# A change to a kernel

A Trainium2 kernel in raw Bass. Each change is traced through the code before it is run; then its result is given, and at the end why.

## The inputs

From the reference program:

~~~python
D_MODEL = 1024
BATCH = 1
SEQ = 512
DEPTH = 2
GRID_W = 64
CTX_LEN = 256
MIX_W = D_MODEL
DA_HEAD_DIM = 64
DA_W = MIX_W // 2
DA_HEADS = DA_W // (2 * DA_HEAD_DIM)
FN_W = MIX_W - DA_W
FN_GROUPS = 4
FN_GW = FN_W // FN_GROUPS
Q_BLOCK = 128
ROPE_THETA = 10000.0
ROPE_AXIS_DIM = DA_HEAD_DIM // 2
HY_FILTER_EMB = 33
HY_FILTER_HIDDEN = 64
HY_DECAY_TARGET = 1e-2
HY_FAST_DECAY = 0.3
HY_SLOW_DECAY = 1.5
FFN_HIDDEN = ((8 * D_MODEL // 3 + 127) // 128) * 128
N_MOD = 6
LN_EPS = 1e-5
F32 = jnp.float32
N_MIXERS = 2
N_HEADS = 8
HEAD_DIM = D_MODEL // N_HEADS
CHUNK = 64
N_GROUPS = 4
EXPERTS_PER_GROUP = 8
N_EXPERTS = N_GROUPS * EXPERTS_PER_GROUP
TOP_K = 2
D_EXPERT = D_MODEL // 2
MOE_BLOCK = 128
EPS = 1e-6
_drawn_inputs = setup_inputs
def setup_inputs(seed=0):
    out = dict(first_inputs(seed))
    for name, value in second_inputs(seed + 1).items():
        if name != "x":
            out[name + "_2"] = value
    return out
def setup_inputs(seed=0):
    import zlib
    import numpy as np
    out = dict(_drawn_inputs(seed))
    spreads = {}
    factors = {'ffn_conv_b': 3.782,
     'da_lam_q2': 2.94,
     'da_subln_g': 8.0,
     'hy_conv_b': 3.182,
     'hy_f_b1': 3.11,
     'hy_f_freq': 4.501,
     'ctx_2': 3.297,
     'c_ctx_2': 4.459,
     'onorm_a_2': 3.862}
    for name, (base, spread) in spreads.items():
        noise = np.random.default_rng([zlib.crc32(name.encode()), seed]).standard_normal(out[name].shape)
        drawn = base * np.exp(spread * noise) if base else spread * noise
        out[name] = jnp.asarray(drawn.astype(out[name].dtype))
    for name, factor in factors.items():
        out[name] = (out[name] * factor).astype(out[name].dtype)
    return out
~~~

## The kernel

This version passes the check below. Parts that the changes do not touch are left out, as marked.

~~~python
import math
from contextlib import ExitStack
import numpy as np
import concourse.bass as bass
from concourse import mybir
F32 = mybir.dt.float32
F32R = mybir.dt.float32r
I32 = mybir.dt.int32
U32 = mybir.dt.uint32
ALU = mybir.AluOpType
ACT = mybir.ActivationFunctionType
AX = mybir.AxisListType
ds = bass.ds
P = 128
D = 1024
KD = D // P
T = 512
# ... lines 18 to 21 left out
ALPHA = (2 * DEPTH) ** 0.25
LN_EPS, RMS_EPS = 1e-5, 1e-6
HEADS = 4
DHEADS = 8
NT = T // P
NTC = TC // P
NTA = NT + NTC
KEYS = TC + T
SLOTS = 4
SLOT = KD * 512
EXPERTS, GROUPS, PER_GROUP = 32, 4, 8
BLOCKS = 2 * T // P + EXPERTS
GRID_W = 64
HID = 64
LAM_INIT = 0.8 - 0.6
_VECTORS = (
    [(f"mod_b{i}", 48) for i in range(2)]
    + [(f"{n}{i}", 8) for n in ("ln1_g", "ln1_b", "ln2_g", "ln2_b") for i in range(2)]
    + [(f"ffn_conv_w{i}{t}", 44) for i in range(2) for t in range(3)]
    + [(f"ffn_conv_b{i}", 44) for i in range(2)]
    + [("da_subln_g", 1)]
    + [(f"hy_conv_w{t}", 24) for t in range(3)] + [("hy_conv_b", 24), ("hy_d", 8)]
    + [(f"ada_b{i}", 48) for i in range(2)]
    + [(f"{n}{i}", 8) for n in ("norm_mix", "norm_ffn") for i in range(2)]
    + [(f"conv_a{t}", 24) for t in range(3)] + [("onorm_a", 1)]
    + [(f"conv_b{t}", 8) for t in range(3)] + [("final_norm", 8)]
    + [(n, 8) for n in ("c", "c_ctx", "c_2", "c_ctx_2")]
)
PAR = {}
_at = 0
for _n, _k in _VECTORS:
    PAR[_n] = (_at, _k)
    _at += _k
NPAR = _at
_CONST_COLS = {}
def _const_layout():
    at = 0
    for name, n in (("ident", P), ("ones", P), ("one_over_d", P), ("one_over_p", P), ("swap", P),
                    ("cum_f", P), ("cum_b", P), ("before", P), ("eps", 4),
                    ("iota", 64), ("iota_neg", 8)):
        _CONST_COLS[name] = (at, n)
        at += n
    return at
NCONST = _const_layout()
def _constants():
    c = np.zeros((P, NCONST), np.float32)
    def put(name, v):
        a, n = _CONST_COLS[name]
        c[:, a:a + n] = v
    j, i = np.arange(P)[:, None], np.arange(P)[None, :]
    put("ident", j == i)
    put("ones", 1.0)
    put("one_over_d", 1.0 / D)
    put("one_over_p", 1.0 / P)
    put("swap", i == (j ^ 16))
    put("cum_f", j <= i)
    put("cum_b", j >= i)
    put("before", j < i)
    put("eps", np.array([LN_EPS, RMS_EPS, 1.0, 0.0]))
    put("iota", np.arange(64)[None, :])
    levels = []
    for s in (1, 2, 4, 8, 16, 32, 64):
        same = (j // (2 * s)) == (i // (2 * s))
        levels.append(same & ((i // s) % 2 == 1) & ((j // s) % 2 == 0))
    levels += [m.T for m in levels]
    masks = -np.stack(levels, 1).reshape(P, 14 * P).astype(np.float32)
    p = np.arange(P)
    inv = np.float32(10000.0) ** (-np.arange(0, 32, 2, dtype=np.float32) / np.float32(32))
    tok = np.arange(T)
    pos = np.where(((p % 64) // 32 == 0)[:, None], (tok // GRID_W)[None, :], (tok % GRID_W)[None, :])
    ang = pos.astype(np.float32) * inv.astype(np.float32)[p % 16][:, None]
    sign = np.where(p % 32 < 16, -1.0, 1.0)[:, None]
    rope = np.concatenate([np.cos(ang), sign * np.sin(ang)], 1).astype(np.float32)
    a = 2 * np.pi * (np.outer(np.arange(P), np.arange(P)) % P) / P
    cs = np.concatenate([np.cos(a), np.sin(a)], 1) / math.sqrt(T * P)
    a = 2 * np.pi * (np.outer(np.arange(T), np.arange(T)) % T) / T
    fl = np.stack([np.cos(a), -np.sin(a)]).reshape(2, NT, P, T).transpose(2, 0, 1, 3).reshape(P, -1)
    ph = 2 * np.pi * (np.outer(2 * np.arange(T) + 1, np.arange(T)) % (4 * T)) / (4 * T)
    order = np.concatenate([np.arange(T // 2), T - 1 - np.arange(T // 2)])
    ph = ph[order]
# ... lines 102 to 108 stand in the diff
    fw = (fb * w).astype(np.float32)
    z = np.concatenate([t, np.cos(fw), -np.sin(fw)], -1).T
    deltas = np.abs(np.linspace(math.log(1e-2) / 1.5, math.log(1e-2) / 0.3, D, dtype=np.float32))
    decay = np.exp(-t * deltas).reshape(2, P, 2, D).transpose(1, 2, 0, 3).reshape(P, -1)
    out = {"const": c, "masks": masks, "rope": rope, "fm_cs": cs, "fm_l": fl, "hy_fwd": fwd, "hy_pair": pair,
           "hy_back": back, "hy_z": z, "hy_decay": decay}
    return {k: np.ascontiguousarray(v, dtype=np.float32) for k, v in out.items()}
class Core:
    def __init__(self, nc, d, stack):
        self.nc, self.d = nc, d
        self.stack = stack
        parts = (("fixed", 0, RING0), ("ring", RING0, W0), ("work", W0, ARENA))
        with ExitStack() as names:
            self.typed = {n: names.enter_context(nc.sbuf_tensor(n + "_rounded", [P, b - a], F32R)) for n, a, b in parts}
        self.areas = [(a, b, stack.enter_context(nc.sbuf_tensor(n, [P, b - a], F32))) for n, a, b in parts]
        self.ps = stack.enter_context(nc.psum_tensor("psum", [P, 8, 512], F32))
        self.kept = {}
        self.stage_end = self.sem("stage_end")
        self.slab_in = [self.sem(f"slab_in{i}") for i in range(SLOTS)]
        self.slab_out = [self.sem(f"slab_out{i}") for i in range(SLOTS)]
        self.slabs = []
        self.arrivals = [0] * SLOTS
        self.norms = self.centred = 0
        self.x = self.view(X0, KD, T)
        self.h = self.view(H0, KD, T)
        self.hc = self.view(HC0, KD, TC)
    def shared(self, name, n):
        if name not in self.kept:
            self.kept[name] = [self.sem(name), 0]
        s, base = self.kept[name]
        self.kept[name][1] += n
        return s, base
    def sem(self, name):
        return self.stack.enter_context(self.nc.semaphore(name))
    def columns(self, at, n):
        for a, b, area in self.areas:
            if a <= at and at + n <= b:
                return area[:, at - a:at - a + n]
    def view(self, at, *dims):
        n = int(np.prod(dims))
        v = self.columns(at, n)
        if len(dims) == 1:
            return v
        names = "abcde"[:len(dims)]
        return v.rearrange(f"p ({' '.join(names)}) -> p {' '.join(names)}", **dict(zip(names[:-1], dims[:-1])))
    def rounded(self, v):
        return bass.AP(tensor=self.typed[v.tensor.name], offset=v.offset, ap=v.ap)
    def score(self, half):
        return self.ps.rearrange("p b n -> p (b n)")[:, 1024 * half:1024 * half + KEYS]
    def pair(self, bank, n):
        return self.ps.rearrange("p b n -> p (b n)")[:, 512 * bank:512 * bank + n]
    def const(self, name):
        a, n = _CONST_COLS[name]
        return self.columns(CONST0 + a, n)
    def eps(self, i):
        a = CONST0 + _CONST_COLS["eps"][0] + i
        return self.columns(a, 1)
    def par(self, name, m=0):
        a = PAR0 + PAR[name][0] + m
        return self.columns(a, 1)
    def pars(self, name):
        a, n = PAR[name]
        return self.columns(PAR0 + a, n)
    def ada(self, layer, what, m):
        a = ADA0 + 64 * layer + 8 * what + m
        return self.columns(a, 1)
    def slab(self, *loads):
        n = len(self.slabs)
        self.arrivals[n % SLOTS] += 16 * len(loads)
        self.slabs.append((loads, self.arrivals[n % SLOTS]))
        return n
    def slot(self, n, *dims):
        return self.view(RING0 + (n % SLOTS) * SLOT, *dims)
    def arrived(self, eng, n):
        eng.wait_ge(self.slab_in[n % SLOTS], self.slabs[n][1])
    def load_slab(self, sp, n):
        if n >= SLOTS:
            sp.wait_ge(self.slab_out[n % SLOTS], n // SLOTS)
        for (off, dims), src in self.slabs[n][0]:
            sp.dma_start(self.view(RING0 + (n % SLOTS) * SLOT + off, *dims), src)\
# ... lines 189 to 196 left out
HC0 = H0 + KD * T
RING0 = HC0 + KD * TC
# ... lines 199 to 237 left out
class Modulation(Stage):
    def __init__(self, core, layer, w, bias, cond, cond_ctx, acc=None, slabs=(0, 12)):
# ... lines 240 to 255 left out
    def vector_slab(self, dve, s):
# ... lines 257 to 265 left out
        for cond, acc in pairs:
            dve.tensor_scalar(acc, w[:, 0, :], c.par(cond, 0), None, ALU.mult)
        for k in range(1, KD):
            dve.drain()
            for cond, acc in pairs:
                ins = dve.scalar_tensor_tensor(out=acc, in0=w[:, k, :], scalar=c.par(cond, k), in1=acc,
# ... lines 272 to 313 left out
class Norm(Stage):
    def __init__(self, core, src, dst, tokens, centre, scale, shift, scratch=None, after=None):
# ... lines 316 to 319 left out
        self.after, self.next = after, None
# ... lines 321 to 330 left out
        self.bank = 1 if centre else 0
# ... lines 332 to 344 left out
        ins = pe.matmul(self.c.ps[:, 0, 0:self.t], self.c.const("one_over_d"), self.src[:, k, :],
                        start=(k == 0), stop=(k == KD - 1))
# ... lines 347 to 350 left out
        ins = pe.matmul(self.c.ps[:, self.bank, 0:self.t], self.c.const("one_over_d"),
                        self.c.view(self.scratch + 512 * k, self.t), start=(k == 0), stop=(k == KD - 1))
# ... lines 353 to 364 left out
    def vector(self, dve):
        c, t = self.c, self.t
        if self.centre:
            dve.wait_ge(self.pe, self.mean_done)
            for k in range(KD):
                dve.tensor_tensor(self.dst[:, k, :], self.src[:, k, :], c.ps[:, 0, 0:t], ALU.subtract)\
# ... lines 371 to 418 left out
def low(c, eng, v, v_high):
    return eng.tensor_tensor(c.rounded(v), v, c.rounded(v_high), ALU.subtract)
def three(c, pe, out, w_high, w_low, x_high, x_low, start, stop):
    for i, (w, x) in enumerate(((w_high, x_high), (w_high, x_low), (w_low, x_high))):
        ins = pe.matmul(out, c.rounded(w), c.rounded(x), start=(start and i == 0), stop=(stop and i == 2))
    return ins
class Parts:
    def __init__(self, core, src, src_high, count, units):
# ... lines 427 to 431 left out
        self.made, self.made0 = core.shared("parts_high", count)
# ... lines 433 to 435 left out
    def open_high(self, act, first, second):
        high(self.c, act, self.unit_high(0), first).then_inc(self.made, 1)
        high(self.c, act, self.unit_high(1), second).then_inc(self.made, 1)
# ... lines 439 to 441 left out
    def open_low(self, dve, first):
        dve.wait_ge(self.made, self.made0 + 1)
# ... lines 444 to 448 left out
    def make_high(self, act, u, w, full, done):
        if full:
            act.wait_ge(full, done)
        high(self.c, act, self.unit_high(u), w).then_inc(self.made, 1)
    def make_low(self, pool, u, w):
        pool.wait_ge(self.made, self.made0 + u + 1)
# ... lines 455 to 538 left out
A_ROPE = A_F + 4 * T
# ... lines 540 to 548 left out
class AttentionIn(Stage):
    BESIDE = [2, 5, 8, 12, 14, 17, 19, 20]
    def __init__(self, core, side):
# ... lines 552 to 560 left out
        self.rope_in, self.swapped, self.table = core.sem("rope_in"), core.sem("rope_swapped"), core.sem("rope_table")
# ... lines 562 to 619 left out
    def gpsimd(self, pool):
        for u in range(1, 16):
            w, w_high = self.unit(u), self.unit_high(u)
            pool.wait_ge(self.parts.made, self.parts.made0 + u + 1)
            low(self.c, pool, w, w_high).then_inc(self.parts.low, 1)
    def scalar(self, act):
        c = self.c
        act.dma_start(c.view(A_ROPE, 2 * T), c.d["rope"]).then_inc(self.table, 16)
# ... lines 628 to 630 left out
        for u in range(2, 16):
# ... lines 632 to 635 left out
            high(c, act, self.unit_high(u), self.unit(u)).then_inc(self.parts.made, 1)
    def vector(self, dve):
        c = self.c
        cos, sin = c.view(A_ROPE, T), c.view(A_ROPE + T, T)
        dve.wait_ge(self.table, 16)
        def rotate(r):
# ... lines 642 to 645 left out
            dve.tensor_tensor(tmp, c.ps[:, 4 + r % 2, :], sin, ALU.mult)
            dve.tensor_tensor(dst, c.view(A_RAW + 512 * (r % 2), T), cos, ALU.mult)
# ... lines 648 to 669 left out
A_RAW_OUT = HC0
class Attention(Stage):
# ... lines 672 to 702 left out
        cols = ((slice(512, KEYS), slice(0, 512)), (slice(0, KEYS - 512), slice(KEYS - 512, KEYS)))[half][wide]
# ... lines 704 to 717 left out
        for half in range(2):
# ... lines 719 to 723 left out
        for half in range(2):
# ... lines 725 to 727 left out
    def probabilities(self, dve, i):
# ... lines 729 to 737 left out
        dve.scalar_tensor_tensor(out=e1, in0=e1, scalar=sm[:, 0:1], in1=e2, op0=ALU.mult, op1=ALU.subtract)
# ... lines 739 to 790 left out
    def vector(self, dve):
# ... lines 792 to 794 left out
        dve.tensor_scalar(self.gain, self.c.par("da_subln_g"), 1.0 - LAM_INIT, None, ALU.mult)
# ... lines 796 to 798 left out
        dve.tensor_tensor(self.lamc, self.lame[:, 0:1], self.lame[:, 1:2], ALU.subtract)
# ... lines 800 to 872 left out
class FfnIn(Stage):
# ... lines 874 to 918 left out
    def scalar(self, act):
# ... lines 920 to 926 left out
        for j, (s, q) in enumerate(self.tiles):
# ... lines 928 to 935 left out
            act.activation(buf, c.ps[:, j % 7, :], ACT.Identity, scale=c.par(f"ffn_conv_w{i}1", m),
                           bias=c.par(f"ffn_conv_b{i}", m)).then_inc(self.centre, 1)
# ... lines 938 to 942 left out
    def vector(self, dve):
# ... lines 944 to 947 left out
        for j, (s, q) in enumerate(self.tiles):
# ... lines 949 to 951 left out
            ins = conv3(dve, buf, c.ps[:, j % 7, :], c.par(f"ffn_conv_w{i}0", m), c.par(f"ffn_conv_w{i}2", m), T)
# ... lines 953 to 965 left out
class FfnOut(Stage):
    def __init__(self, core, i, gate):
# ... lines 968 to 975 left out
        self.made, self.made0 = core.shared("parts_high", NF)
# ... lines 977 to 1001 left out
    def scalar(self, act):
        c = self.c
        for kt in range(NF):
# ... lines 1005 to 1008 left out
            high(c, act, self.row_high(kt), self.row(kt)).then_inc(self.made, 1)
# ... lines 1010 to 1012 left out
    def vector(self, dve):
        c = self.c
        for kt in range(NF):
            dve.wait_ge(self.made, self.made0 + kt + 1)
# ... lines 1017 to 1028 left out
Y_HB = Y_HF + NT * D
Y_VT = H0
Y_BUF = Y_HB + NT * D
Y_ACC = Y_BUF + 2 * T
# ... lines 1033 to 1036 left out
class HyenaFilter(Stage):
    def __init__(self, core):
        super().__init__(core)
        (self.inputs, self.tables, self.lin, self.reduced, self.sine, self.raw, self.windowed,
         self.absolute, self.summed, self.sumdiff, self.spec, self.spec_out) = (
            core.sem("hyf_" + n) for n in ("inputs", "tables", "lin", "reduced", "sine", "raw", "windowed",
                "absolute", "summed", "sumdiff", "spec", "spec_out"))
# ... lines 1044 to 1055 left out
        self.tab = core.view(Y_TAB, 2, 2, 2, T // 2)
        self.abs, self.total = core.view(HC0, 2, D), core.view(Y_BUF, D)
        core.hy_norm = core.view(ADA0 + 256 - 16, KD)
# ... lines 1059 to 1071 left out
    def scalar(self, act):
        d = self.c.d
        act.dma_start(self.decay, d["hy_decay"].rearrange("p (k n) -> p k n", k=NT)).then_inc(self.tables, 16)
        act.dma_start(self.tab, d["hy_pair"].rearrange("p (a b k n) -> p a b k n", a=2, b=2, k=2)).then_inc(self.tables, 16)
# ... lines 1076 to 1085 left out
    def vector(self, dve):
# ... lines 1087 to 1118 left out
        for t in range(NT):
            dve.tensor_tensor(self.diff[:, t, :], self.hb[:, t, :], self.hf[:, t, :], ALU.subtract).then_inc(self.sumdiff, 1)
        for j in range(8):
            part, g, half = j // 4, j // 2 % 2, j % 2
            cols = slice(512 * half, 512 * half + 512)
            even, odd = c.ps[:, 2 * (j % 3), :], c.ps[:, 2 * (j % 3) + 1, :]
            dve.wait_ge(self.spec, j + 1)
            dve.tensor_copy(self.k[:, part, g, cols], even)
            dve.drain()
            a, b = (self.k[:, part, g, cols], odd) if part == 0 else (odd, self.k[:, part, g, cols])
            dve.tensor_tensor(self.k[:, part, 2 + g, cols], a, b, ALU.subtract)
            dve.drain()
            dve.tensor_tensor(self.k[:, part, g, cols], self.k[:, part, g, cols], odd, ALU.add).then_inc(self.spec_out, 1)
# ... lines 1132 to 1137 left out
        dve.wait_ge(self.spec, 9)
        dve.reciprocal(c.hy_norm, c.ps[:, 7, 0:KD])
    def tensor(self, pe):
# ... lines 1141 to 1148 left out
        tokens = self.hid.rearrange("p (n two) -> p two n", two=2)
# ... lines 1150 to 1156 left out
        for j in range(8):
# ... lines 1158 to 1163 left out
            for odd in range(2):
                for t in range(2):
                    if half == 0 and g == 0:
                        pe.wait_ge(self.sumdiff, NT * part + 2 * odd + t + 1)
                    ins = pe.matmul(c.ps[:, 2 * (j % 3) + odd, :], self.tab[:, part, odd, t, P * g:P * g + P],
                                    src[:, 2 * odd + t, 512 * half:512 * half + 512], start=(t == 0), stop=(t == 1))
            ins.then_inc(self.spec, 1)
# ... lines 1171 to 1174 left out
        ins.then_inc(self.spec, 1)
        pe.wait_ge(self.spec_out, 8)
class HyenaIn(Stage):
    def __init__(self, core, side):
        super().__init__(core)
        self.side = side
        w = core.d["hy_w_in"][0]
        self.order = [m for part in (1, 2, 0) for m in range(8 * part, 8 * part + 8)]
        self.n = []
        side.add_slab()
        for s in range(6):
            self.n.append(core.slab(k_slab(w, P * self.order[4 * s], P * self.order[4 * s] + 512)))
            side.add_slab()
            if s < 5:
                side.add_slab()
        self.full, self.full0 = core.shared("tile_full", 24)
        self.centre, self.centre0 = core.shared("tile_centre", 24)
        self.conv, self.conv0 = core.shared("tile_used", 24)
        self.parts = Parts(core, [core.h], [core.view(Y_TAB, KD, T)], 24, unit_ring(core, HC0, 2))
    def unit(self, j):
        return self.c.slot(self.n[j // 4], KD, 512)[:, :, P * (j % 4):P * (j % 4) + P]
    def dst(self, j):
        c = self.c
        if j < 8:
            return c.view(Y_HB + T * j, T)
        if j < 16:
            return c.view(Y_BUF + T * (j % 2), T)
        return c.view(Y_HF + T * (j - 16), T)
    def second_low(self, dve):
        pass
    def open_units(self, act):
        self.c.arrived(act, self.n[0])
        self.parts.open_high(act, self.unit(0), self.unit(1))
    def tensor(self, pe):
        c = self.c
        for j, m in enumerate(self.order):
            n = self.n[j // 4]
            if j >= 7:
                pe.wait_ge(self.conv, self.conv0 + j - 6)
            if j == 0:
                zero, one = self.parts.first_two(pe, (c.ps[:, 0, :], c.ps[:, 1, :]), (self.unit(0), self.unit(1)))
                zero.then_inc(self.full, 1)
                one.then_inc(self.full, 1)
            elif j > 1:
                self.parts.product(pe, c.ps[:, j % 7, :], j, self.unit(j)).then_inc(self.full, 1)
            if j % 4 == 3:
                c.used(pe.drain(), n)
            if j % 2 == 0 and j >= 4:
                self.side.tensor_slab(pe, j // 2 - 2)
        for s in (10, 11):
            self.side.tensor_slab(pe, s)
    def scalar(self, act):
        c = self.c
        for j, m in enumerate(self.order):
            act.wait_ge(self.full, self.full0 + j + 1)
            if j + 2 < 24:
                if (j + 2) % 4 == 0:
                    c.arrived(act, self.n[(j + 2) // 4])
                self.parts.make_high(act, j + 2, self.unit(j + 2), None, 0)
            if 10 <= j < 16:
                act.wait_ge(self.conv, self.conv0 + j - 1)
            act.activation(self.dst(j), c.ps[:, j % 7, :], ACT.Identity, scale=c.par("hy_conv_w1", m),
                           bias=c.par("hy_conv_b", m)).then_inc(self.centre, 1)
    def gpsimd(self, pool):
        for j in range(1, 24):
            self.parts.make_low(pool, j, self.unit(j))
    def vector(self, dve):
        c = self.c
        self.side.vector_slab(dve, 0)
        for j, m in enumerate(self.order):
            dve.wait_ge(self.centre, self.centre0 + j + 1)
            ins = conv3(dve, self.dst(j), c.ps[:, j % 7, :], c.par("hy_conv_w0", m), c.par("hy_conv_w2", m), T)
            if 8 <= j < 16:
                dve.drain()
                x1 = self.dst(j - 8)
                ins = dve.tensor_tensor(x1, x1, self.dst(j), ALU.mult)
            ins.then_inc(self.conv, 1)
            if j % 2 == 1 and j < 22:
                self.side.vector_slab(dve, j // 2 + 1)
        self.side.finish(dve)
class HyenaConv(Stage):
    def __init__(self, core):
        super().__init__(core)
        (self.table, self.turned, self.turned_out, self.spec, self.prod, self.y, self.y_out) = (
            core.sem("hyc_" + n) for n in ("table", "turned", "turned_out", "spec", "prod", "y", "y_out"))
        self.v, self.x0 = core.view(Y_HB, KD, T), core.view(Y_HF, KD, T)
# ... lines 1261 to 1271 stand in the diff
            t, half = i // 2, i % 2
            if i >= 4:
                pe.wait_ge(self.turned_out, i - 3)
            for m in range(4):
                ins = pe.transpose(c.ps[:, i % 4, P * m:P * m + P], self.v[:, 4 * half + m, P * t:P * t + P],
# ... lines 1277 to 1300 stand in the diff
        for i in range(8):
# ... lines 1302 to 1331 stand in the diff
B_END = B_Y + KD * T
class ShortConv(Stage):
    def __init__(self, core):
        super().__init__(core)
        w = core.d["w_in_b_2"][0]
        self.order = [m for part in (1, 2, 0) for m in range(8 * part, 8 * part + 8)]
        self.n = [core.slab(k_slab(w, P * self.order[4 * s], P * self.order[4 * s] + 512)) for s in range(6)]
        self.full, self.full0 = core.shared("tile_full", 24)
        self.free, self.free0 = core.shared("tile_used", 24)
        self.parts = Parts(core, [core.h], [core.view(B_END, KD, T)], 24, unit_ring(core, B_END + KD * T, UNITS))
    def unit(self, j):
        return self.c.slot(self.n[j // 4], KD, 512)[:, :, P * (j % 4):P * (j % 4) + P]
    def second_low(self, dve):
        self.parts.make_low(dve, 1, self.unit(1))
    def open_units(self, act):
        self.c.arrived(act, self.n[0])
        self.parts.open_high(act, self.unit(0), self.unit(1))
    def tensor(self, pe):
        c = self.c
        for j, m in enumerate(self.order):
            if j >= 8:
                pe.wait_ge(self.free, self.free0 + j - 7)
            if j == 0:
                zero, one = self.parts.first_two(pe, (c.ps[:, 0, :], c.ps[:, 1, :]), (self.unit(0), self.unit(1)))
                zero.then_inc(self.full, 1)
                one.then_inc(self.full, 1)
            elif j > 1:
                self.parts.product(pe, c.ps[:, j % 8, :], j, self.unit(j)).then_inc(self.full, 1)
            if j % 4 == 3:
                c.used(pe.drain(), self.n[j // 4])
    def scalar(self, act):
        c = self.c
        self.parts.make_high(act, 2, self.unit(2), None, 0)
        for j in range(UNITS, 24):
            if j % 4 == 0:
                c.arrived(act, self.n[j // 4])
            self.parts.make_high(act, j, self.unit(j), self.full, self.full0 + j - UNITS + 1)
    def vector(self, dve):
        c = self.c
        rows = T // GRID_W
        for j in range(2, UNITS):
            self.parts.make_low(dve, j, self.unit(j))
        for j in range(24):
            m = j % 8
            ps = c.ps[:, j % 8, :]
            u, y = c.view(B_U + T * m, T), c.view(B_Y + T * m, T)
            if j + UNITS < 24:
                self.parts.make_low(dve, j + UNITS, self.unit(j + UNITS))
            dve.wait_ge(self.full, self.full0 + j + 1)
            if j < 8:
                dve.tensor_copy(u, ps).then_inc(self.free, 1)
                continue
            dve.drain()
            if j >= 16:
                dve.tensor_tensor(y, y, ps, ALU.mult).then_inc(self.free, 1)
                continue
            dve.tensor_tensor(u, u, ps, ALU.mult).then_inc(self.free, 1)
            dve.drain()
            dve.tensor_scalar(y, u, c.par("conv_b1", m), None, ALU.mult)
            for tap, name in ((-1, "conv_b0"), (1, "conv_b2")):
                dve.drain()
                if m < 4:
                    uv = u.rearrange("p (r g) -> p r g", r=rows)
                    yv = y.rearrange("p (r g) -> p r g", r=rows)
                    src = uv[:, :, 0:GRID_W - 1] if tap < 0 else uv[:, :, 1:GRID_W]
                    dst = yv[:, :, 1:GRID_W] if tap < 0 else yv[:, :, 0:GRID_W - 1]
                else:
                    src = u[:, 0:T - GRID_W] if tap < 0 else u[:, GRID_W:T]
                    dst = y[:, GRID_W:T] if tap < 0 else y[:, 0:T - GRID_W]
                dve.scalar_tensor_tensor(out=dst, in0=src, scalar=c.par(name, m), in1=dst,
                                         op0=ALU.mult, op1=ALU.add)
G_MASK = W0
G_GATE = G_MASK + 14 * P
G_G, G_BETA, G_GC = G_GATE, G_GATE + 96, G_GATE + 192
G_T1, G_T2 = G_GATE + 288, G_GATE + 384
G_ROW = G_GATE + 480
G_Z = G_GATE + 512
G_Q = G_Z + T
G_K = G_Q + T
G_V = G_K + KEYS
# ... lines 1412 to 1425 left out
class DeltaGates(Stage):
    def __init__(self, core):
# ... lines 1428 to 1433 left out
        self.t1, self.t2 = v(G_T1, NTA, 16), v(G_T2, NTA, 16)
# ... lines 1435 to 1448 left out
    def scalar(self, act):
# ... lines 1450 to 1459 left out
        act.activation(self.t2, self.t1, ACT.Abs)
        act.drain()
        act.activation(self.t2, self.t2, ACT.Exp, scale=-1.0)
        act.drain()
        act.activation(self.t2, self.t2, ACT.Ln, bias=c.eps(2)).then_inc(self.soft, 1)
    def vector(self, dve):
# ... lines 1466 to 1471 left out
        dve.tensor_tensor(self.t1, ba[:, :, 16:32], row(self.dt), ALU.add).then_inc(self.shifted, 1)
        dve.wait_ge(self.soft, 1)
        dve.scalar_tensor_tensor(out=self.t1, in0=self.t1, scalar=0.0, in1=self.t2, op0=ALU.max, op1=ALU.add)
        dve.drain()
        dve.tensor_tensor(self.t1, self.t1, row(self.alog), ALU.mult)
        dve.drain()
        dve.tensor_scalar(self.g, self.t1, -1.0, None, ALU.mult).then_inc(self.gate, 1)
# ... lines 1479 to 1482 left out
class DeltaHeads(Stage):
# ... lines 1484 to 1488 left out
    def __init__(self, core):
# ... lines 1490 to 1503 left out
        core.mix = v(G_MIX, KD, T)
        self.before = len(core.slabs)
# ... lines 1506 to 1510 left out
        self.made, self.made0 = core.shared("parts_high", 4 * DHEADS)
        self.low, self.low0 = core.shared("parts_low", 4 * DHEADS)
    def weight_high(self, act, h, part):
        self.wait(act, h, "slab", 64)
        high(self.c, act, self.slab_high[:, part], self.slab_dst()[:, part]).then_inc(self.made, 1)
    def weights_low(self, pool, h):
        for part in range(4):
            pool.wait_ge(self.made, 4 * h + (self.made0 + part + 1))
# ... lines 1519 to 1616 left out
        for part in range(4):
# ... lines 1618 to 1631 left out
        part, ctx = self.TILES[i]
# ... lines 1633 to 1679 left out
        part, ctx = self.TILES[i]
# ... lines 1681 to 1692 left out
        part, ctx = self.TILES[i]
# ... lines 1694 to 1899 left out
    def vector_head(self, dve, h, more):
# ... lines 1901 to 1999 left out
        dve.scalar_tensor_tensor(out=c.view(G_MIX, KD * T)[:, ds(h * T, T)], in0=self.o, scalar=c.par("onorm_a"),
# ... lines 2001 to 2017 left out
M_G = HC0
M_GT = H0
PAD = 1 << 20
TABLE = (BLOCKS + 2) * P
class Route(Stage):
    def __init__(self, core, i, norm):
        super().__init__(core)
        self.i, self.norm = i, norm
        self.per = {"w": 32, "turned": 8, "turned_out": 8, "stored": 16, "logits": 2, "rowed": 1, "gsub": 1, "gexp": 1,
                    "esub": 1, "eexp": 1, "rank": 1, "filled": 16, "placed": 128, "back": 16,
# ... lines 2028 to 2031 left out
        (self.w, self.turned, self.turned_out, self.stored, self.logits, self.gsub, self.gexp, self.esub,
         self.eexp, self.rank, self.filled, self.placed, self.back, self.hot_done, self.dest_done,
         self.vals_done, self.rowed, self.planned) = (
            core.shared("route_" + n, 0)[0] for n in ("w", "turned", "turned_out", "stored", "logits",
                "gsub", "gexp", "esub", "eexp", "rank", "filled", "placed", "back", "hot_done",
# ... lines 2037 to 2039 left out
        def new(*dims):
            a = at[0]
            at[0] += int(np.prod(dims))
# ... lines 2043 to 2047 left out
        self.both = new(NT, EXPERTS)
# ... lines 2049 to 2064 left out
    def scalar(self, act):
# ... lines 2066 to 2078 left out
        act.dma_start(c.view(M_IDX, BLOCKS + 2, 2).bitcast(I32), c.d["table"].rearrange("(b p) c -> p b c", p=P))\
            .then_inc(self.back, 16)
        act.wait_ge(self.back, self.base["back"] + 16)
    def gpsimd(self, pool):
# ... lines 2083 to 2094 left out
        pool.dma_start(c.d["table"].rearrange("(p b) c -> p (b c)", p=P), self.padv).then_inc(self.filled, 16)
        pool.wait_ge(self.filled, self.base["filled"] + 16)
        pool.wait_ge(self.dest_done, self.base["dest_done"] + 1)
        for k in range(2):
            for t in range(NT):
                pool.indirect_dma_start(c.d["table"], bass.IndirectOffsetOnAxis(ap=self.dest[:, k, t:t + 1], axis=0),
# ... lines 2101 to 2124 left out
        ins = pe.matmul(c.ps[:, 5, 0:32 * NT], c.const("before"), self.both.rearrange("p t e -> p (t e)"),
                        start=False, stop=True, skip_group_check=True)
        ins.then_inc(self.rank, 1)
    def vector(self, dve):
# ... lines 2129 to 2163 left out
        dve.tensor_tensor(self.eg, self.lg[:, :, 0:GROUPS], col(mg, GROUPS), ALU.subtract).then_inc(self.gsub, 1)
# ... lines 2165 to 2179 left out
        dve.tensor_tensor(self.e8, le, col(m8, PER_GROUP), ALU.subtract).then_inc(self.esub, 1)
# ... lines 2181 to 2203 left out
        cnt, nb, part, ends, base = new(EXPERTS), new(EXPERTS), new(EXPERTS), new(EXPERTS), new(NT, EXPERTS)
# ... lines 2205 to 2213 left out
        tt(part, ends, nb, ALU.subtract)
# ... lines 2215 to 2231 left out
class Experts(Stage):
    DEEP = 4
    ROOM = 12
    def __init__(self, core, i, weights, route):
# ... lines 2236 to 2241 left out
        (self.clear, self.turned, self.gt_high, self.gt, self.silu, self.prod, self.hturned, self.ht_high, self.ht,
         self.y_out, self.gidx, self.sidx, self.settled, self.made, self.low, self.multiplied) = (
            core.shared("expert_" + n, 0)[0] for n in ("clear", "turned", "gt_high", "gt", "silu", "prod",
                "hturned", "ht_high", "ht", "y_out", "gidx", "sidx", "settled", "made", "low", "multiplied"))
# ... lines 2246 to 2324 left out
    def scatter_block(self, pool, step, i, o):
# ... lines 2326 to 2330 left out
        pool.wait_ge(self.y_out, 4 * i + (2 * o + 3))
# ... lines 2332 to 2364 left out
    def tensor(self, pe):
# ... lines 2366 to 2368 left out
        if self.i == 0:
            for s in (self.silu, self.prod, self.hturned, self.y_out):
# ... lines 2371 to 2380 left out
        def hidden(i, o):
            for j in range(2):
                pe.wait_ge((self.silu, self.prod)[j], 2 * i + (o + 1))
# ... lines 2384 to 2394 left out
        def result(i, o):
            pe.wait_ge(self.ht, 2 * i + o)
            pe.wait_ge(self.y_out, 4 * i + (2 * o - 1))
# ... lines 2398 to 2408 left out
        def turn_hidden(i, o):
            pe.wait_ge(self.prod, 2 * i + (o + 2))
# ... lines 2411 to 2433 left out
    def scalar(self, act):
        c = self.c
        first, more = self.steps(act)
        def make_high(i, o, u):
# ... lines 2438 to 2442 left out
            act.activation(c.rounded(self.unit_high(o, u)), self.unit_raw(o, u), ACT.Copy).then_inc(self.made, 1)
        def silu(i, o):
            self.wait_units(act, i, o, 1)
            act.wait_ge(self.prod, 2 * i + (o + 1))
# ... lines 2447 to 2455 left out
        def result(i, o):
            self.wait_units(act, i, o, 5)
            self.wait_sent(act, i, o - 1)
            act.activation(self.y_sb[:, (o - 1) % 2, 512:D], c.ps[:, 6, :], ACT.Copy).then_inc(self.y_out, 1)
        def skip(n):
            for _ in range(n):
                act.drain().then_inc(self.made, 1)
# ... lines 2463 to 2495 left out
    def vector(self, dve):
        c = self.c
        first, more = self.steps(dve)
        def make_low(i, o, u):
            dve.wait_ge(self.made, self.units(i, o, u))
            low(c, dve, self.unit_raw(o, u), self.unit_high(o, u)).then_inc(self.low, 1)
        def product(i, o):
# ... lines 2503 to 2505 left out
            dve.tensor_tensor(self.hh, self.s_sb, c.ps[:, 3, :], ALU.mult).then_inc(self.prod, 1)
        def gt(i, o):
            for half in range(2):
                dve.wait_ge(self.gt_high, 4 * i + (2 * o + half + 1))
                hi, lo = (v[:, 4 * half:4 * half + 4, :].rearrange("p k n -> p (k n)") for v in (self.gt_hi, self.gt_lo))
                dve.tensor_tensor(c.rounded(lo), c.ps[:, half, :], c.rounded(hi), ALU.subtract).then_inc(self.gt, 1)
        def ht(i, o):
            dve.wait_ge(self.ht_high, 2 * i + (o + 1))
            hi, lo = (v.rearrange("p k n -> p (k n)") for v in (self.ht_hi, self.ht_lo))
            dve.tensor_tensor(c.rounded(lo), c.ps[:, 4, :], c.rounded(hi), ALU.subtract).then_inc(self.ht, 1)
        def result(i, o):
            self.wait_units(dve, i, o, 5)
            self.wait_sent(dve, i, o - 1)
            dve.tensor_copy(self.y_sb[:, (o - 1) % 2, 0:512], c.ps[:, 5, :]).then_inc(self.y_out, 1)
# ... lines 2520 to 2595 left out
def stages(core):
    c, d = core, core.d
    out = []
    def add(s, joined=False):
# ... lines 2600 to 2605 left out
    def p(name):
        return lambda m: c.par(name, m)
# ... lines 2608 to 2614 left out
        before = add(Norm(c, c.x, c.h, T, True, g(i, 1), g(i, 0), scratch=Y_HF if i else W0), joined=True)
# ... lines 2616 to 2670 left out
def build(nc, d):
    with ExitStack() as stack:
        core = Core(nc, d, stack)
        plan = stages(core)
        block = stack.enter_context(nc.Block())
# ... lines 2676 to 2723 left out
def layout(inputs):
    a = {k: np.asarray(v) for k, v in inputs.items()}
# ... lines 2726 to 2737 left out
    vec["da_subln_g"], vec["hy_conv_b"], vec["hy_d"] = a["da_subln_g"][0], a["hy_conv_b"][0], a["hy_d"][0]
    vec["onorm_a"], vec["final_norm"] = a["onorm_a_2"][0], a["final_norm_2"]
    vec["c"], vec["c_ctx"], vec["c_2"], vec["c_ctx_2"] = a["c"][0], a["c_ctx"], a["c_2"][0], a["c_ctx_2"]
    rows = np.concatenate([vec[n].reshape(k, P) for n, k in _VECTORS])
    arrays = {n: np.ascontiguousarray(a[n]) for n in _WEIGHTS}
    arrays["vectors"] = np.ascontiguousarray(rows.T)
    arrays["x_t"] = np.ascontiguousarray(a["x"][0].T)
    arrays["ctx_t"] = np.ascontiguousarray(a["ctx"][0].T)
    arrays["ctx2_t"] = np.ascontiguousarray(a["ctx_2"][0].T)
    arrays.update(_constants())
    return arrays
def tensors(nc, arrays):
# ... lines 2750 to 2754 left out
    d["table"] = nc.dram_tensor("table", (TABLE, 2), I32).ap()
    return d
def kernel(**inputs):
# ... lines 2758 to 2764 left out
    return np.ascontiguousarray(r.results[0]["out_t"].T)[None]
~~~

## The check

Each version is built for the chip and then run in the instruction-level simulator with its race detector on. The run must end, and the outputs must be finite and agree with the reference within bounds. A version can fail by a data race, a semaphore race, a deadlock, NaN or inf, wrong values, a read of memory that it has not written, or a refusal by the build. The simulator fills memory that was never written with NaN and refuses most reads of bytes that still belong to an earlier tile. The race detector takes semaphore waits and drains, with what follows from them, as order. Queue order serves between TensorE's matmuls and transposes, except in the row-tile case below; on another engine it does not order a compute instruction's write after an earlier compute instruction's read, whatever the distance. It also counts as data races, when nothing orders them, two engines on one PSUM bank and 32-partition quadrant, reads included; two matmuls from different row tiles of one tiling mode into one bank and quadrant; and two Pool instructions in which different Q7 cores both read or both write the same 16 partitions, the cores being counted from each operand's start partition. A wait on an engine's compute instruction covers its earlier compute instructions. Most reads of SBUF or PSUM bytes last written under another tensor's name are refused, padding included.

## Change 1, to the kernel above

~~~diff
--- before.py
+++ after.py
@@ -102,7 +102,8 @@
     fwd = np.stack([np.cos(ph.T), np.sin(ph.T)]).reshape(2, NT, P, T).transpose(2, 0, 1, 3).reshape(P, -1)
     pair = np.stack([np.cos(ph.T), np.sin(ph.T)])[:, :, 0:T // 2].reshape(2, 2, P, 2, T // 2)
     pair = pair.transpose(2, 0, 3, 1, 4).reshape(P, -1)
-    back = (np.stack([np.cos(ph), np.sin(ph)]) / T).reshape(2, NT, P, T).transpose(2, 0, 1, 3).reshape(P, -1)
+    back = np.stack([np.cos(ph), np.sin(ph)])[:, 0:T // 2].reshape(2, 2, P, T // 2, 2) / T
+    back = back.transpose(2, 0, 1, 4, 3).reshape(P, -1)
     t = np.linspace(0.0, 1.0, T, dtype=np.float32)[:, None]
     w = (np.float32(2.0 * math.pi) * np.arange(T, dtype=np.float32)[:, None] / np.float32(T)).astype(np.float32)
     fb = np.linspace(1e-4, 15, 16, dtype=np.float32)[None, :]
@@ -1261,11 +1262,12 @@
         self.vt = core.view(Y_VT, NT, D)
         self.tab = core.view(Y_TAB, 2, NT, T)
         self.k = core.view(Y_K, 2, NT, D)
+        self.back = core.view(HC0, 2, 2, T)
+        self.made = core.view(Y_BUF, 4, T)
         core.mix = self.x0
     def scalar(self, act):
         act.dma_start(self.tab, self.c.d["hy_fwd"].rearrange("p (a k n) -> p a k n", a=2, k=NT)).then_inc(self.table, 16)
-        act.wait_ge(self.prod, 8)
-        act.dma_start(self.tab, self.c.d["hy_back"].rearrange("p (a k n) -> p a k n", a=2, k=NT)).then_inc(self.table, 16)
+        act.dma_start(self.back, self.c.d["hy_back"].rearrange("p (a k n) -> p a k n", a=2, k=2)).then_inc(self.table, 16)
     def tensor(self, pe):
         c = self.c
         for i in range(8):
@@ -1277,24 +1279,28 @@
                                    c.const("ident"))
             ins.then_inc(self.turned, 1)
         pe.wait_ge(self.turned_out, 8)
-        pe.wait_ge(self.table, 16)
+        pe.wait_ge(self.table, 32)
         for i in range(8):
-            f, half = i // 2, i % 2
-            if i >= 2:
-                pe.wait_ge(self.prod, i - 1)
+            half, g, b = i // 4, i // 2 % 2, i % 2
+            f = 2 * b + g
+            if i >= 4:
+                pe.wait_ge(self.prod, i // 2 - 1)
             for part in range(2):
                 for t in range(NT):
-                    ins = pe.matmul(c.ps[:, 4 + 2 * (i % 2) + part, :], self.tab[:, part, t, P * f:P * f + P],
+                    ins = pe.matmul(c.ps[:, 2 * (i % 4) + part, :], self.tab[:, part, t, P * f:P * f + P],
                                     self.vt[:, t, 512 * half:512 * half + 512], start=(t == 0), stop=(t == NT - 1))
             ins.then_inc(self.spec, 1)
-        pe.wait_ge(self.table, 32)
         for m in range(KD):
+            pe.wait_ge(self.prod, 3 if m < 4 else 4)
             if m >= 4:
                 pe.wait_ge(self.y_out, m - 3)
-            for f in range(NT):
-                for part in range(2):
-                    ins = pe.matmul(c.ps[:, m % 4, :], self.k[:, part, f, P * m:P * m + P], self.tab[:, part, f, :],
-                                    start=(f + part == 0), stop=(f == NT - 1 and part == 1))
+            for odd in range(2):
+                for g in range(2):
+                    for part in range(2):
+                        ins = pe.matmul(c.ps[:, m % 4, 256 * odd:256 * odd + 256],
+                                        self.k[:, part, 2 * odd + g, P * m:P * m + P],
+                                        self.back[:, part, g, 256 * odd:256 * odd + 256],
+                                        start=(g + part == 0), stop=(g + part == 2))
             ins.then_inc(self.y, 1)
     def vector(self, dve):
         c = self.c
@@ -1302,30 +1308,43 @@
             t, half = i // 2, i % 2
             dve.wait_ge(self.turned, i + 1)
             dve.tensor_copy(self.vt[:, t, 512 * half:512 * half + 512], c.ps[:, i % 4, :]).then_inc(self.turned_out, 1)
-        t1, t2 = c.view(Y_BUF, T), c.view(Y_BUF + T, T)
-        for i in range(8):
-            f, half = i // 2, i % 2
+        for i in range(4):
+            half, g = i // 2, i % 2
             cols = slice(512 * half, 512 * half + 512)
-            kre, kim = self.k[:, 0, f, cols], self.k[:, 1, f, cols]
-            vre, vs = c.ps[:, 4 + 2 * (i % 2), :], c.ps[:, 5 + 2 * (i % 2), :]
-            dve.wait_ge(self.spec, i + 1)
-            dve.tensor_tensor(t1, kim, vs, ALU.mult)
-            dve.tensor_tensor(t2, kim, vre, ALU.mult)
-            dve.drain()
-            dve.tensor_tensor(kim, kre, vs, ALU.mult)
-            dve.tensor_tensor(kre, kre, vre, ALU.mult)
-            dve.drain()
-            dve.tensor_tensor(kre, kre, t1, ALU.add)
-            dve.tensor_tensor(kim, kim, t2, ALU.subtract)
+            for b in range(2):
+                n = 2 * i + b
+                kre, kim = self.k[:, 0, 2 * b + g, cols], self.k[:, 1, 2 * b + g, cols]
+                vre, vs = c.ps[:, 2 * (n % 4), :], c.ps[:, 2 * (n % 4) + 1, :]
+                re, im = self.made[:, 2 * b, :], self.made[:, 2 * b + 1, :]
+                dve.wait_ge(self.spec, n + 1)
+                dve.tensor_tensor(re, kim, vs, ALU.mult)
+                dve.tensor_tensor(im, kim, vre, ALU.mult)
+                dve.drain()
+                dve.tensor_tensor(kim, kre, vs, ALU.mult)
+                dve.tensor_tensor(kre, kre, vre, ALU.mult)
+                dve.drain()
+                dve.tensor_tensor(re, kre, re, ALU.add)
+                dve.tensor_tensor(im, kim, im, ALU.subtract)
+                dve.drain()
+            re_a, im_a, re_b, im_b = (self.made[:, n, :] for n in range(4))
+            dve.tensor_tensor(self.k[:, 0, g, cols], re_a, re_b, ALU.add)
+            dve.tensor_tensor(self.k[:, 0, 2 + g, cols], re_a, re_b, ALU.subtract)
+            dve.tensor_tensor(self.k[:, 1, g, cols], im_a, im_b, ALU.subtract)
+            dve.tensor_tensor(self.k[:, 1, 2 + g, cols], im_a, im_b, ALU.add)
             dve.drain().then_inc(self.prod, 1)
+        t1 = c.view(Y_BUF, T)
+        def by_parity(v):
+            return v.rearrange("p (n two) -> p two n", two=2)
+        halves = t1.rearrange("p (two n) -> p two n", two=2)
         for m in range(KD):
             dve.wait_ge(self.y, m + 1)
             dve.tensor_scalar(t1, c.ps[:, m % 4, :], c.hy_norm[:, m:m + 1], None, ALU.mult)
             dve.drain()
-            dve.scalar_tensor_tensor(out=t1, in0=self.v[:, m, :], scalar=c.par("hy_d", m), in1=t1,
+            dve.scalar_tensor_tensor(out=halves, in0=by_parity(self.v[:, m, :]), scalar=c.par("hy_d", m), in1=halves,
                                      op0=ALU.mult, op1=ALU.add)
             dve.drain()
-            dve.tensor_tensor(self.x0[:, m, :], self.x0[:, m, :], t1, ALU.mult).then_inc(self.y_out, 1)
+            x0 = by_parity(self.x0[:, m, :])
+            dve.tensor_tensor(x0, x0, halves, ALU.mult).then_inc(self.y_out, 1)
             dve.drain()
 B_U = W0
 B_Y = B_U + KD * T
~~~

### Trace

1. The diff, hunk by hunk.
 - `back`: the `hy_back` array shrinks from 4096 to 2·2·2·256 = 2048 columns, ordered (part, g, parity, n).
 - `__init__`: adds `self.back` at `HC0` (2,2,512) and `self.made` at `Y_BUF` (4,512).
 - `scalar`: two DMAs on `table` back to back; the wait on `prod` 8 is gone.
 - `tensor`, forward: waits `table` 32; index becomes (half, g, b), PSUM banks 0 to 7, waits on `prod`.
 - `tensor`, back: waits `prod` 3 or 4, two 256-column groups per bank `m % 4`, moving operand `self.back`.
 - `vector`: four trips, each over two spectral tiles, then a sum/difference fold into `self.k`; the output phase uses parity views of `v` and `x0`.

2. Does the fold equal the old inverse sum? `ph` rows are frequency f with angle a = 2π(2f+1)n/(4T). `order` puts T-1-f at row 256+f, whose angle is πn - a. So its cos is (-1)^n cos a and its sin is -(-1)^n sin a. For even n the sum is (Re_a+Re_b)cos + (Im_a-Im_b)sin; for odd n it is (Re_a-Re_b)cos + (Im_a+Im_b)sin. The four final lines write `k[0,g]` = re_a+re_b, `k[0,2+g]` = re_a-re_b, `k[1,g]` = im_a-im_b and `k[1,2+g]` = im_a+im_b. PE reads `self.k[:, part, 2*odd+g, ...]`. Signs and slots match.

3. Table layout. `[:, 0:T // 2].reshape(2, 2, P, T // 2, 2)` has axes part, g, p, n, parity, with time = 2n+parity. `transpose(2, 0, 1, 4, 3)` gives p, part, g, parity, n. Column 256·odd+n is therefore time 2n+odd, and `self.back[:, part, g, 256*odd:...]` picks it. The factor 1/T is applied once. The DMA rearrange with a=2, k=2 leaves n = 512 and the destination is [128,2,2,512], so sizes agree. The declaration of `hy_back` in DRAM is in left-out lines.

4. Product algebra. `re` = kim·vs and `im` = kim·vre; then kim = kre·vs and kre = kre·vre; then re = kre+re and im = kim-im. The old code made kre·vre+kim·vs and kre·vs-kim·vre. These are equal. Tile f = 2b+g: b=0 is the first half of the rows, b=1 the mirror.

5. Index match between PE and DVE. PE i=5: half 1, g 0, b 1, f=2, banks 2 and 3. DVE n=5 comes from i=2, b=1: half 1, g 0, `2*b+g` = 2, banks `2*(5%4)` = 2 and 3. PE i=7: half 1, g 1, f=3, banks 6 and 7; DVE i=3, b=1 gives the same.

6. PSUM reuse in the forward part. The transposes used banks 0 to 3, and `pe.wait_ge(self.turned_out, 8)` comes after every copy from them. PE i=0..3 fill banks 0 to 7 without a `prod` wait. i=4 and 5 wait `prod` 1 and rewrite banks 0 to 3, which DVE trip 0 read (n=0,1). i=6 and 7 wait `prod` 2 and rewrite banks 4 to 7, read in trip 1. Is there a cycle? Trips 0 and 1 need `spec` 1 to 4, all issued before any `prod` wait; trip 2 needs 5 and 6, obtainable after `prod` 1; trip 3 needs 7 and 8 after `prod` 2. No cycle.

7. Back part. For m=0..3 PE waits `prod` 3 and writes banks 0 to 3. Their last readers are n=4,5 in trip 2, which ends with the drain carrying `prod` 3. Meanwhile trip 3 reads banks 4 to 7, so no bank is shared. PE reads `k` columns 0 to 511, finished at `prod` 2, while DVE writes columns 512 to 1023. For m=4..7 the wait is `prod` 4, plus `y_out` m-3: m=4 reuses bank 0 after `y_out` 1, whose increment follows the read of bank 0. m=7 waits `y_out` 4.

8. Accumulation flags. In each bank, parity 0 runs (g,part) = (0,0),(0,1),(1,0),(1,1) with start at sum 0 and stop at sum 2. Parity 1 then starts in the same bank. The Trainium skill's PSUM page says that `first_mm` clears bits for the whole bank, not data, and harms only a group still open. Parity 0 is complete by then, so its columns keep their sums.

9. `self.back` at `HC0`. RING0 = HC0 + KD·TC = HC0+2048 (with TC = 256), and the view needs 2·2·512 = 2048: an exact fit inside `fixed`. Who held these bytes? `HyenaIn` used `unit_ring(core, HC0, 2)`, two highs of 1024 words under the rounded name. They are read by Pool in `make_low` and by PE in `product`. Could the DMA land before those reads end? The DMA to `self.tab` overwrites Y_TAB, where the `HyenaIn` activation highs were read by PE until product 23, and it leaves at the same point. PE's last product needs Pool's last low. The same boundary therefore covers both regions. The boundary code itself is left out. The reads use `fixed`, the name under which the DMA writes, so no stale-name read occurs.

10. Semaphore `table`: two increments of 16 with only a wait for 32. The DMA page warns that a partial count from two DMAs in flight proves nothing; the full total does. Removing ACT's `prod` wait leaves ACT early at the stage end, but nothing it now does in this stage overwrites `tab`.

11. `self.made`: Y_BUF to Y_BUF+2048, while Y_ACC = Y_BUF+2T = Y_BUF+1024. The second half lies on Y_ACC and onwards. The side modulation is done before this stage, since `self.side.finish(dve)` ends `HyenaIn`, and DVE first writes `made` after `spec` 1, which follows all PE work of the earlier stage. Does `made` reach `tab` or `k`? The places of `Y_TAB` and `Y_K` are in left-out lines, so the check stays open.

12. DVE hazards. `re`/`im` are written, drained, rewritten in place, and drained. The fold reads `made` and writes `k`; the drain with `prod` precedes the next trip's writes to `made[0]`. `t1` aliases `made[0]` and also follows that drain. The adjacent pair `kim = kre·vs`, `kre = kre·vre` has a write of `kre` after an earlier read without a drain. It is the very pair, same operands and adjacency, that stood in the version stated to pass; the change adds no such write elsewhere.

13. Output phase. `halves` is [P,2,256] over t1, column 256·two+n, and `by_parity(v)` is [P,2,256] at 2n+two: equal shapes, matching times. x0 is updated in place through the same view, so its token order stays natural. VectorE takes one PSUM tensor input at most in each instruction, and strided SBUF operands are legal. Drains stand between the three dependent instructions.

14. Weighing. Algebra, layout, bank reuse and semaphore counts all close. The riskiest new access is the write to `made` beyond Y_BUF+1024, whose end against Y_TAB or Y_K no printed line fixes. Next comes the early DMA to `HC0`, closed by the ordering shared with the `self.tab` load. No printed line shows a fault, so the forecast is that the version passes.

Verdict before the run: it passes the check (chance of passing: 86 in 100).

### Result

The version passed the check. It also gave the right result on a Trainium2 chip.

## Why change 1 passed

A near version failed with a data race:

~~~text
PsumBankConflict: PSUM bank conflict (core 0): PE WRITE(psum) and the earlier DVE READ(psum) both use PSUM bank 0, partitions 0-31, and nothing orders them: the earlier instruction is DVE instruction #1080 and engine PE is only synchronized with DVE instructions through #1076.
Prior Instruction I-16167 : DVE TensorTensor out=[dt.float32@work_set+512:[[24338, 128], [1, 512]]] in=[dt.float32@work_set+512:[[24338, 128], [1, 512]], dt.float32@psum_set:[[4096, 128], [1, 512]]] op=AluOpType.mult 
[cut]
~~~

From that version to this one:

~~~diff
--- before.py
+++ after.py
@@ -1292,5 +1292,5 @@
             ins.then_inc(self.spec, 1)
         for m in range(KD):
-            pe.wait_ge(self.prod, 2 if m < 4 else 4)
+            pe.wait_ge(self.prod, 3 if m < 4 else 4)
             if m >= 4:
                 pe.wait_ge(self.y_out, m - 3)
~~~

The easiest place to break is the start of the back transform. PE m=0 to 3 write banks 0 to 3 (`c.ps[:, m % 4, ...]`), and DVE trip 2 (n=4 and 5) still reads exactly those as `vre` and `vs`. `prod` rises once per trip, after a drain, so only `prod` 3 says trip 2 is over. The line `pe.wait_ge(self.prod, 3 if m < 4 else 4)` waits for that. Trip 3 reads banks 4 to 7, so overlap with it is harmless.

The near version waited for 2. PE already had `prod` 2 from `i // 2 - 1` at i=6 and 7, so that wait ordered nothing new. Its message names a PE write and a DVE read of bank 0 by a multiply in place at `work_set+512`. This fits `kre = kre·vre` with half 1, f=0: n=4, in trip 2. PE was synchronized through #1076 and the read is #1080. The match of offset 512 to `k` is likely, since `Y_K` is not printed.

The rule is in the message and on the PSUM page of the Trainium skill: two engines must not use one bank and quadrant at once. On a chip that is a `PSUM_COLLISION`. The near version on a chip: not run.

The trace in hindsight. The forecast was right. Step 7 decided it: it ties banks 0 to 3 to n=4 and 5 and to "the drain carrying `prod` 3", and it separates the `k` columns. Step 6 supports it with waits of 1 for i=4 and 5 and of 2 for i=6 and 7. 

Steps 9 and 11 rested on left-out lines: the stage boundary and the places of `Y_TAB` and `Y_K`. The simulator pass settles both for the checker, and the chip run gave the right result. Step 12 left the undrained write of `kre` after its read resting on the passing version; the run shows the checker accepts it. Step 14 ranked `made` as the riskiest, while the near version broke at the wait that step 7 had closed.

To carry over. When a change spreads products over more PSUM banks and starts the next matmul phase early, find the last reader of each bank that phase writes, and check that the wait count covers that reader's trip, not just the operand's producer.
